# A change to a kernel

A Trainium2 kernel in raw Bass. Each change is traced through the code before it is run; then its result is given, and at the end why.

## The inputs

From the reference program:

~~~python
D_MODEL = 1024
BATCH = 1
SEQ = 256
DEPTH = 2
DEC_BATCH = 8
DEC_SEQ = 8
PAST_LEN = 2048
PAGE_SIZE = 128
POOL_GROUPS = 4
POOL_GROUP_DIM = 128
POOL_WIDTH = POOL_GROUPS * POOL_GROUP_DIM
POOL_WINDOWS = (2, 4, 8, 16)
POOL_BUF = max(POOL_WINDOWS) - 1
POOL_OUT_GROUP = D_MODEL // POOL_GROUPS
CONV_WIDTH = 512
CONV_KERNEL = 31
CONV_BUF = CONV_KERNEL - 1
DN_HEADS = 4
DN_DK = 128
DN_DV = 128
DN_QK = DN_HEADS * DN_DK
DN_V = DN_HEADS * DN_DV
QKV_WIDTH = 2 * DN_QK + DN_V
SHORT_KERNEL = 4
SHORT_BUF = SHORT_KERNEL - 1
CHUNK = 64
N_BRANCH = 3
POOL_OFF = 0
CONV_A_OFF = POOL_OFF + POOL_WIDTH
CONV_B_OFF = CONV_A_OFF + CONV_WIDTH
QKV_OFF = CONV_B_OFF + CONV_WIDTH
Z_OFF = QKV_OFF + QKV_WIDTH
DNA_OFF = Z_OFF + DN_V
DNB_OFF = DNA_OFF + DN_HEADS
GATE_OFF = DNB_OFF + DN_HEADS
IN_COLS = GATE_OFF + N_BRANCH * D_MODEL
D_FF = 2816
N_EXPERTS = 8
TOP_K = 2
D_FF_EXPERT = 1408
N_DENSE = (DEPTH + 1) // 2
N_MOE = DEPTH // 2
DEEPNORM_ALPHA = (2 * DEPTH) ** 0.25
~~~

The reference program's inputs, by name, type and shape:

~~~text
x_prompt: float32 [1, 256, 1024]
x_sample: float32 [8, 8, 1024]
state_pool: float32 [2, 8, 15, 512]
state_conv: float32 [2, 8, 30, 512]
state_qkv_conv: float32 [2, 8, 3, 1536]
state_delta: float32 [2, 8, 4, 128, 128]
w_in: float32 [2, 1024, 6664]
w_pool: float32 [2, 4, 128, 256]
pool_scale: float32 [2, 1024]
w_dw: float32 [2, 31, 512]
b_dw: float32 [2, 512]
conv_ln_g: float32 [2, 512]
conv_ln_b: float32 [2, 512]
w_conv_out: float32 [2, 512, 1024]
w_short: float32 [2, 4, 1536]
a_log: float32 [2, 4]
dt_bias: float32 [2, 4]
dn_norm_g: float32 [2, 128]
w_dn_out: float32 [2, 512, 1024]
w_out: float32 [2, 1024, 1024]
ln1_g: float32 [2, 1024]
ln1_b: float32 [2, 1024]
ffn_wg: float32 [1, 1024, 2816]
ffn_wu: float32 [1, 1024, 2816]
ffn_wd: float32 [1, 2816, 1024]
w_router: float32 [1, 1024, 8]
b_router: float32 [1, 8]
moe_wg: float32 [1, 8, 1024, 1408]
moe_wu: float32 [1, 8, 1024, 1408]
moe_wd: float32 [1, 8, 1408, 1024]
ln2_g: float32 [2, 1024]
ln2_b: float32 [2, 1024]
~~~

## The kernel

This version passes the check below. Parts that the changes do not touch are left out, as marked.

~~~python
import numpy as np
DEPTH, D, SEQ, NSEQ, TS = 2, 1024, 256, 8, 8
T = SEQ + NSEQ * TS
KT = D // 128
H = 4
CK, SK_, PB = 31, 4, 15
CB, SB = CK - 1, SK_ - 1
FT = 11
NE = 8
CAP = 128
ALPHA = (2 * DEPTH) ** 0.25
CHUNK = 64
# ... lines 13 to 16 left out
FUNIT = FT * 128
# ... lines 18 to 22 left out
U_YP = U_G + N_G
# ... lines 24 to 28 left out
NOUT = 6 + 1 + H
FU = 2 * FT + 8
MG, MU, MD = 8, 8, FT
MN = MG + MU + MD
# ... lines 33 to 39 stand in the diff
               ("dn_g", 1), ("ln1_g", 8), ("ln1_b", 8), ("ln2_g", 8), ("ln2_b", 8), ("a_log", 4), ("dt", 4)):
    PAR[_n] = (_at, _w)
    _at += _w
NPAR = _at
CON = {}
_at = 0
# ... lines 46 to 52 stand in the diff
def build(nc, io):
    import concourse.bass as bass
    from concourse import mybir
    from contextlib import ExitStack
# ... lines 57 to 59 left out
    with ctx:
        base = (nc.sbuf_base + 31) // 32 * 32
        def size(shape):
            return (int(np.prod(shape[1:])) * 4 + 31) // 32 * 32
        def lay(at, *plan):
            out = []
            for name, shape, dt in plan:
                assert base + at + size(shape) <= nc.sbuf_usable_end, (name, base + at + size(shape))
                out.append(nc.alloc_sbuf_tensor_at(name, shape, dt, offset=base + at))
# ... lines 69 to 75 stand in the diff
            ("raw", [128, 3, 2, UNIT], f32),
            ("Wh", [128, 3, UNIT], f32r), ("Wl", [128, 3, UNIT], f32r),
            ("wab", [128, KT, 8], f32), ("wrt", [128, KT, NE], f32), ("brt", [128, NE], f32),
            ("sq", [128, 2, T], f32), ("std", [128, T], f32), ("rstd", [128, T], f32),
            ("ab", [128, 3, 8], f32),
            ("sc", [128, 9, 3, 4], f32),
# ... lines 82 to 88 stand in the diff
        (cxp, cxs, pxp, pxs, E1) = lay(EXT, ("cxp", [128, H, CB + SEQ], f32), ("cxs", [128, H, NSEQ, CB + TS], f32),
                                       ("pxp", [128, H, PB + SEQ], f32), ("pxs", [128, H, NSEQ, PB + TS], f32))
        (Ss, E2) = lay(EXT, ("Ss", [128, H, NSEQ, 128], f32))
        (qxp, qxs, qh, qT, kT, vT, Z, S, oT, tp, ts, TEMP) = lay(
# ... lines 93 to 103 left out
        (vblk, _) = lay(E3 - size([1, 2, T]) - 4 * size([1, H, 128]), ("vblk", [64, NSEQ, 128], f32))
        (pw, _) = lay(max(E1, E2), ("pw", [128, 2, PB + SEQ], f32))
# ... lines 106 to 111 left out
        (gexp, _) = lay(HT, ("gexp", [128, NE, 128], f32))
        (mraw, mh, ml, sg1, ACC) = lay(TOP, ("mraw", [128, MRAW, FUNIT], f32), ("mh", [128, MS, FUNIT], f32r),
                                       ("ml", [128, MS, FUNIT], f32r), ("sg1", [128, FUNIT], f32))
        assert ACC == HT + 2 * size([128, FT, T])
        (yh0, yl0, yh1, rk, rc, _) = lay(ACC + size([128, KT, T]), ("yh0", [128, D], f32r), ("yl0", [128, D], f32r),
                                         ("yh1", [128, D], f32r), ("rk", [128, 5, 3, NE], f32), ("rc", [128, 2, 3, NE, NE], f32))
        (yl1, _) = lay(SQAT, ("yl1", [128, D], f32r))
        assert size([1, D]) <= size([1, KT, NE]) + size([1, NE]) + size([1, 2, T]) + size([1, T])
        yh, yl = (yh0, yh1), (yl0, yl1)
        (sqx, _) = lay(sum(size(s) for s in ([1, NCON], [1, DEPTH, NPAR], [1, KT, T])), ("sqx", [128, KT, T], f32))
        XS = sum(size(s) for s in ([1, NCON], [1, DEPTH, NPAR], [1, KT, T]))
        (xeh, xel, xth, xtl, hTh, hTl, PT, Pm, E7) = lay(
            XS, ("xeh", [128, 2, KT, 2 * CAP], f32r), ("xel", [128, KT, 2 * CAP], f32r),
            ("xth", [128, 3, D], f32r), ("xtl", [128, 3, D], f32r),
# ... lines 126 to 131 stand in the diff
        def C(name, rows=128):
            o, w = CON[name]
            return con[0:rows, o:o + w]
        def ones(rows=128, n=128):
            return C("ones", rows).broadcast_to([rows, n])
        def picked(i):
            o, _ = CON["pick"]
# ... lines 139 to 141 left out
        def P(l, name, i=0):
            o, _ = PAR[name]
# ... lines 144 to 148 left out
        xa_in, xb_in, par_in, con_in, qh_in = sem("xa_in"), sem("xb_in"), sem("par_in"), sem("con_in"), sem("qh_in")
        state_in, ss_in, out_done = sem("state_in"), sem("ss_in"), sem("out_done")
        raw_in = [sem(f"raw_in{i}") for i in range(3)]
        w_hi, w_lo, unit_done = sem("w_hi"), sem("w_lo"), sem("unit_done")
        evict_act, evict_dve = sem("evict_act"), sem("evict_dve")
        hist_zero, vch, ach = sem("hist_zero"), sem("vch"), sem("ach")
        qc_done, qt_done, qs_done, sqr_done = sem("qc_done"), sem("qt_done"), sem("qs_done"), sem("sqr_done")
        ssq_done, nrm_root, nrm_inv = sem("ssq_done"), sem("nrm_root"), sem("nrm_inv")
        tails_done = sem("tails_done")
        ab_done, ab_copied, ab_act, ab_dve = sem("ab_done"), sem("ab_copied"), sem("ab_act"), sem("ab_dve")
        glu_done, conv_dve, tap_made, tap_added, z_done, d_made = sem("glu_done"), sem("conv_dve"), sem("tap_made"), sem("tap_added"), sem("z_done"), sem("d_made")
        ln_sum, ln_cent, ln_sq, ln_sqs = sem("ln_sum"), sem("ln_cent"), sem("ln_sq"), sem("ln_sqs")
        ln_std, ln_norm, aff_done, caff_done = sem("ln_std"), sem("ln_norm"), sem("aff_done"), sem("caff_done")
        yp_seen = sem("yp_seen")
        csig, csilu = sem("csig"), sem("csilu")
        split_hi, split_lo = sem("split_hi"), sem("split_lo")
        yp_done, mix_done = sem("yp_done"), sem("mix_done")
        dmm, d_act, d_dve = sem("dmm"), sem("d_act"), sem("d_dve")
        gb_made, dif_made, kdec_made, eg_made = sem("gb_made"), sem("dif_made"), sem("kdec_made"), sem("eg_made")
        arg_made, dec_made, xy0_made = sem("arg_made"), sem("dec_made"), sem("xy0_made")
        s_zero, rms_sq, rms_sum, rms_inv, o_made = sem("s_zero"), sem("rms_sq"), sem("rms_sum"), sem("rms_inv"), sem("o_made")
        vblk_made = sem("vblk_made")
        fraw_in = [sem(f"fraw_in{i}") for i in range(5)]
        f_hi, f_lo, f_done = sem("f_hi"), sem("f_lo"), sem("f_done")
        f_silu, f_uev, f_dev, f_h = sem("f_silu"), sem("f_uev"), sem("f_dev"), sem("f_h")
        f_hhi, f_hlo, acc_init = sem("f_hhi"), sem("f_hlo"), sem("acc_init")
        rt_done, rt_top, rt_exp, gx_made, gb_done, gb_copied = (
            sem("rt_done"), sem("rt_top"), sem("rt_exp"), sem("gx_made"), sem("gb_done"), sem("gb_copied"))
        xsum, asum, fsum, acc_summed = sem("xsum"), sem("asum"), sem("fsum"), sem("acc_summed")
        ab_made, ab_moved, rt_made, rt_moved = sem("ab_made"), sem("ab_moved"), sem("rt_made"), sem("rt_moved")
# ... lines 179 to 186 stand in the diff
        acc_ready = sem("acc_ready")
        block = ctx.enter_context(nc.Block())
        def rows(t):
            return 128 if t < 2 else 64
        def cols(t):
            return slice(128 * t, 128 * t + rows(t))
# ... lines 193 to 252 left out
        def tap_at(l, i, k):
            return (l * (4 - PTAP) + i - PTAP) * CK + k + 1
        def e_range(l):
# ... lines 256 to 266 stand in the diff
        def overflow(eng):
            eng.wait_ge(flag_made, 1)
            return eng.value_load(flag[0:1, 0:1], min_val=0, max_val=1) > 0
# ... lines 270 to 328 left out
        def _(sp):
# ... lines 330 to 336 left out
            def load_experts(l):
                lo, hi = e_range(l)
                with sp.Fori(lo, hi) as e:
                    for i in range(FU):
                        sp.wait_ge(f_lo, e * FU + (i + 1))
                        k = KT if i < 2 * FT else FT
                        if l == 0:
                            o = i * UNIT if i < 2 * FT else 2 * FT * UNIT + (i - 2 * FT) * FUNIT
                            src = io["w_ffn"][bass.ds(e, 1), :, o:o + k * 128].rearrange("e p n -> p (e n)")
                            dst = fraw[:, i % 5, 0:k * 128]
                        else:
# ... lines 348 to 353 left out
                            dst = fraw[:, i % 5, 0:k * 128].rearrange("p (k n) -> p k n", n=128)
                        sp.dma_start(dst, src).then_inc(fraw_in[i % 5], 16)
            sp.dma_start(X[:, 0:4, :], io["x"][:, 0:4, :]).then_inc(xa_in, 16)
            for l in range(DEPTH):
# ... lines 358 to 365 left out
                if l == 0:
                    for dst, src in ((con[:, :], io["con"]), (wrt[:, :, :], io["w_router"]), (brt[:, :], io["b_router"])):
                        sp.dma_start(dst, src).then_inc(con_in, 16)
                for dst, src in ((wab[:, :, :], io["w_ab"][l]), (cxs[:, :, :, :], io["st_conv"][l]),
                                 (pxs[:, :, :, :], io["st_pool"][l])):
                    sp.dma_start(dst, src).then_inc(state_in, 16)
                for b in range(2, NB):
                    load_block(l, b)
                    if b == (U_G + 20) // 2:
# ... lines 375 to 377 left out
                        for dst, src in ((io["o_conv_p"][l], cxp[:, :, SEQ:]), (io["o_conv_s"][l], cxs[:, :, :, :]),
                                         (io["o_pool_p"][l], pxp[:, :, SEQ:]), (io["o_pool_s"][l], pxs[:, :, :, :]),
                                         (io["o_qkv_p"][l], tp[:, :, :]), (io["o_qkv_s"][l], ts[:, :, :, :])):
                            sp.dma_start(dst, src).then_inc(out_done, 16)
# ... lines 382 to 396 left out
                else:
                    for n in range(MT):
                        if n >= MRAW:
                            sp.wait_ge(*m_rest(n - MRAW))
                        e, i = divmod(n, MN)
                        o = min(i, MG + MU) * FUNIT + max(i - MG - MU, 0) * D
                        sp.dma_start(mraw[:, n % MRAW, 0:mwidth(i)], io["w_moe"][e, :, o:o + mwidth(i)])\
                            .then_inc(m_raw[n % MRAW], 16)
                    with sp.If(overflow(sp)):
                        sp.wait_ge(m_acc, 4 * NE)
                        load_experts(l)
            for m in range(0, KT, 2):
                sp.wait_ge(aff_done, shifts(DEPTH, 1) - KT + m + 2)
                sp.dma_start(io["y"][:, m:m + 2, :], X[:, m:m + 2, :]).then_inc(out_done, 16)
            sp.wait_ge(out_done, (NOUT * DEPTH + KT // 2) * 16)
        @block.gpsimd
        def _(pool):
            def expert_rests(l):
                with pool.Fori(*e_range(l)) as e:
                    for i in range(FU):
                        w = UNIT if i < 2 * FT else FUNIT
                        pool.wait_ge(f_hi, e * FU + (i + 1))
                        pool.tensor_tensor(fl[:, i % 3, 0:w], fraw[:, i % 5, 0:w],
                                           fh[:, i % 3, 0:w].bitcast(f32), ALU.subtract).then_inc(f_lo, 1)
            def sums(ready, n0, done, d0):
                for m in range(1, KT):
# ... lines 423 to 425 left out
                    pool.tensor_tensor(rstd[:, :], acc[:, 0, :] if m == 1 else rstd[:, :], acc[:, m, :], ALU.add)\
                        .then_inc(done, 1)
                pool.wait_ge(done, d0 + KT - 1)
            def tap(l, i, k):
                if k == 0:
                    return
                n = tap_at(l, i, k)
# ... lines 433 to 438 stand in the diff
                    pool.wait_ge(split_lo, x_split(l))
                for z in (cxp[:, :, 0:CB], pxp[:, :, 0:PB], qxp[:, :, 0:SB], ab[:, :, :]):
                    pool.memset(z, 0.0).then_inc(hist_zero, 1)
                for kind, x in STEPS:
                    if kind == "ptap":
                        tap(l, *x)
                    elif kind == "unit" and x > U_WO:
                        m = x - U_WO
                        pool.wait_ge(*evicted(l, FIRST[x]))
                        if m > 1:
                            pool.wait_ge(xsum, l * (KT - 1) + m - 1)
                        pool.tensor_tensor(rstd[:, :], X[:, 0, :] if m == 1 else rstd[:, :], X[:, m, :], ALU.add)\
                            .then_inc(xsum, 1)
                if l == 0:
# ... lines 453 to 465 stand in the diff
                        sums(f_dev, 8 + 8 * (1 + NE), fsum, 0)
                pool.sem_inc(acc_summed, 1)
        @block.scalar
        def _(act):
# ... lines 470 to 474 left out
            def head(n):
# ... lines 476 to 482 left out
                act.activation(Wh[:, n % 3, :], raw[:, b % 3, u % 2, :], ACT.Copy).then_inc(w_hi, 1)
            def unit(l, u):
# ... lines 485 to 489 left out
                if u < U_AB:
# ... lines 491 to 501 left out
                    act.activation(ts[:, u, :, :], sa[:, :, TS - SB:TS], ACT.Copy).then_inc(tails_done, 1)
                    act.activation(qxp[:, u % 2, SB:], pr, ACT.Copy)
                    act.activation(qxs[:, u % 2, :, SB:], sa, ACT.Copy).then_inc(evict_act, 1)
                elif u < U_POOL:
                    i = (u - U_AB) // 2
                    if (u - U_AB) % 2 == 0:
                        act.activation(cxp[:, i, CB:], pr, ACT.Copy, scale=0.5)
                        act.activation(cxs[:, i, :, CB:], sa, ACT.Copy, scale=0.5).then_inc(evict_act, 1)
# ... lines 510 to 513 left out
                elif u < U_Z:
                    act.activation(pxp[:, u - U_POOL, PB:], pr, ACT.Copy)
                    act.activation(pxs[:, u - U_POOL, :, PB:], sa, ACT.Copy).then_inc(evict_act, 1)
# ... lines 517 to 538 left out
            def tap(l, i, k):
# ... lines 540 to 545 left out
                dst = cacc[:, i, :] if k == 0 else G[:, 20 + n % 4, :]
# ... lines 547 to 557 left out
            def qact(l, i):
                dst = (qT, kT, vT)[i // 4][:, i % 4, :]
# ... lines 560 to 562 left out
                act.activation(yb[:, i % 2, :], dst, ACT.Tanh, scale=0.5).then_inc(qt_done, 1)
                if i < 8:
# ... lines 565 to 567 left out
                    act.activation(sq[:, i % 2, :], dst, ACT.Square).then_inc(sqr_done, 1)
# ... lines 569 to 639 left out
            def delta(l, t, name):
# ... lines 641 to 668 left out
                elif name == "NT":
                    act.activation(NT[0:r, :, 0:r], b4[0:r], ACT.Copy).then_inc(inc, 1)
                elif name == "u":
                    if t < 2:
                        act.activation(uu[:, :, :], b4, ACT.Copy).then_inc(inc, 1)
                    else:
                        act.activation(uu[:, :, 0:r], b4, ACT.Copy).then_inc(inc, 1)
                elif name == "w":
                    act.activation(wT[:, :, 0:r], b4, ACT.Copy).then_inc(inc, 1)
                elif name == "v":
                    act.activation(vn[0:r, :, :], b[0:r, :].rearrange("p (h n) -> p h n", h=H), ACT.Copy).then_inc(inc, 1)
# ... lines 680 to 691 left out
            def rms(l, h):
                act.wait_ge(o_made, l * 4 + h + 1)
                act.activation(Xh[:, 4 + h, :], oT[:, h, :], ACT.Copy).then_inc(split_hi, 1)
            def mix(l, m):
                act.wait_ge(mix_done, l * 8 + m + 1)
                act.activation(Mh[:, m, :], G[:, m, :], ACT.Copy).then_inc(split_hi, 1)
            def fhead(e, i):
# ... lines 699 to 701 left out
                act.activation(fh[:, i % 3, 0:w], fraw[:, i % 5, 0:w], ACT.Copy).then_inc(f_hi, 1)
            def ffn(l):
                lo, hi = e_range(l)
                def hhead(e, j):
# ... lines 706 to 709 left out
                    act.activation(Hh[:, j, :], hf[:, j % 2, :], ACT.Copy).then_inc(f_hhi, 1)
# ... lines 711 to 731 left out
            def router(l):
                act.wait_ge(rt_made, 1)
                act.activation(std[0:8, :], PS[6][0:8, 0:T], ACT.Copy).then_inc(rt_moved, 1)
# ... lines 735 to 741 left out
            def mhead(n):
                w = mwidth(n % MN)
                act.wait_ge(*m_loaded(n))
                if n >= MS:
                    act.wait_ge(m_done, n - MS + 1)
                act.activation(mh[:, n % MS, 0:w], mraw[:, n % MRAW, 0:w], ACT.Copy).then_inc(m_hi, 1)
            def experts():
# ... lines 749 to 756 left out
                mhead(3)
                for n in range(6):
                    act.wait_ge(m_g, n + 1)
# ... lines 760 to 770 stand in the diff
                        act.wait_ge(m_sc, 8 * (e // 2))
                    for c in range(2):
                        act.activation(yh[e % 2][:, 512 * c:512 * c + 512], PS[6 + c][:, :], ACT.Copy, scale=gslot[:, e:e + 1])\
                            .then_inc(m_yhi, 1)
                for n in range(MT):
                    e, i = divmod(n, MN)
                    if i == 0 and e:
# ... lines 778 to 798 stand in the diff
                            act.activation(hTh[:, 4 * c:4 * c + k, :],
# ... lines 800 to 806 stand in the diff
                    act.wait_ge(xa_in if m < 4 else xb_in, 16)
                act.activation(Xh[:, m, :], X[:, m, :], ACT.Copy).then_inc(split_hi, 1)
                if m % 4 == 3:
                    head(m // 4)
            for l in range(DEPTH):
# ... lines 812 to 840 left out
                else:
                    router(l)
                    experts()
                    with act.If(overflow(act)):
                        act.wait_ge(m_acc, 4 * NE)
                        for m in range(KT):
                            act.activation(Xh[:, m, :], X[:, m, :], ACT.Copy).then_inc(split_hi, 1)
# ... lines 848 to 851 left out
        def _(pe):
# ... lines 853 to 856 left out
            def part(l, u, p):
# ... lines 858 to 862 left out
                if u < U_YP or u >= U_WO:
                    xh, xl = (Xh, Xl) if u < U_YP else (Mh, Ml)
                    if p == 0:
                        bank_free(pe, l, g)
                    for k in (2 * p, 2 * p + 1):
                        if u == 0:
                            pe.wait_ge(split_lo, x_split(l) - KT + k + 1)
# ... lines 870 to 1083 left out
            def experts():
# ... lines 1085 to 1090 left out
                for s in range(3):
                    ins = pe.matmul(PS[7][:, 32:40], ones(rows(s)), rk[0:rows(s), 3, s, :], start=(s == 0), stop=(s == 2))
                ins.then_inc(pos_done, 1)
                def gather(bank, src, pair, n):
                    for k in range(2):
                        f = 256 * n + 128 * k
                        for t in range(3):
                            ins = pe.matmul(bank[:, 256 * k:256 * k + 256], src[0:rows(t), t, f:f + 128],
# ... lines 1099 to 1116 stand in the diff
                    for j in range(2):
                        for t in range(3):
                            ins = pe.transpose(PS[3 + j][:, cols(t)], Pm[0:rows(t), e // 2 % 2, t, j, :].bitcast(f32),
                                               C("ident", rows(t))[:, 0:rows(t)])
                    ins.then_inc(m_pt, 1)
# ... lines 1122 to 1128 stand in the diff
                    o = PS[6 + m % 2][:, 0:T]
                    for j in range(2):
                        pe.matmul(o, yl[j][:, c], PT[:, j, :], start=(j == 0), stop=False)
                        ins = pe.matmul(o, yh[j][:, c], PT[:, j, :], start=False, stop=(j == 1))
                    ins.then_inc(m_sc, 1)
                def wide(n, banks, w, xh, xl, first, last):
                    pe.wait_ge(*m_rest(n))
                    for c in range(len(banks)):
                        v = min(512, w - 512 * c)
                        o = banks[c][:, 0:v]
                        s = slice(512 * c, 512 * c + v)
                        pe.matmul(o, xl, mh[:, n % MS, s], start=first, stop=False)
# ... lines 1141 to 1146 stand in the diff
                    if n >= 2:
                        pe.wait_ge(xt_dve, n - 1 if n < 4 else 6)
                    gather(PS[(7, 6, 0, 1, 2, 3, 4, 5)[n]], xth if n < 4 else xtl, 0, n % 4)
                for e in range(NE):
                    h = slice(CAP * (e % 2), CAP * (e % 2) + CAP)
                    if e <= NE - 2:
                        pe.wait_ge(m_xea, XA0 + 2 * e)
                        pe.wait_ge(m_xev, XV0 + 2 * e)
# ... lines 1155 to 1198 stand in the diff
                        wide(e * MN + MG + MU + k, PS[6:8], D, hTh[:, k, :], hTl[:, k, :], k == 0, k == MD - 1)
                for m in range(8):
                    scatter(NE // 2 - 1, m)
            def ffn(l):
                lo, hi = e_range(l)
                with pe.Fori(lo, hi) as e:
                    for i in range(FU):
# ... lines 1206 to 1215 left out
                        n, xh, xl = (KT, Xh, Xl) if i < 2 * FT else (FT, Hh, Hl)
# ... lines 1217 to 1251 left out
        def _(dve):
# ... lines 1253 to 1261 left out
            def qconv(l, i):
                dst = (qT, kT, vT)[i // 4][:, i % 4, :]
# ... lines 1264 to 1281 left out
            def qact(l, i):
                dst = (qT, kT, vT)[i // 4][:, i % 4, :]
# ... lines 1284 to 1287 left out
            def glu(l, i):
# ... lines 1289 to 1291 left out
                dve.scalar_tensor_tensor(out=cxs[:, i, :, CB:], in0=seqs(std[:, SEQ:T]), scalar=1.0,
                                         in1=cxs[:, i, :, CB:], op0=ALU.add, op1=ALU.mult).then_inc(glu_done, 1)
            def z_silu(l, i):
                dve.wait_ge(*evicted(l, U_Z + i))
                dve.scalar_tensor_tensor(out=Z[:, i, :], in0=sq[:, i % 2, :], scalar=1.0, in1=Z[:, i, :],
                                         op0=ALU.add, op1=ALU.mult).then_inc(z_done, 1)
# ... lines 1298 to 1426 left out
            def delta(l, t, name):
# ... lines 1428 to 1440 left out
                if name[0] == "n":
                    i = int(name[1])
                    dst = (qT if i < 4 else kT)[:, i % 4, :]
# ... lines 1444 to 1487 left out
                elif name == "A":
                    link(dve.tensor_tensor(decT[0:r, :, 0:r], decT[0:r, :, 0:r], over(C("cum_" + p, r), H), ALU.mult))
                    dve.wait_ge(*read(l, 0, "n3"))
                    dst = eg[:, :, :] if t < 2 else wT[:, :, 64:128]
# ... lines 1492 to 1496 left out
                    link(dve.tensor_tensor(XX[0:r, :, 0:r], XX[0:r, :, 0:r], over(C("ident", r)[:, 0:r], H), ALU.add))
                    dve.wait_ge(*read(l, t, "NT"))
                    link(dve.tensor_tensor(YY[0:r, :, 0:r], NT[0:r, :, 0:r], lev(0, "lev0t"), ALU.mult))
                    dve.tensor_tensor(YY[0:r, :, 0:r], YY[0:r, :, 0:r], over(C("ident", r)[:, 0:r], H), ALU.add)\
# ... lines 1501 to 1551 left out
            def wrest(n):
# ... lines 1553 to 1557 left out
                dve.tensor_tensor(Wl[:, n % 3, :], raw[:, b % 3, u % 2, :],
                                  Wh[:, n % 3, :].bitcast(f32), ALU.subtract).then_inc(w_lo, 1)
            def part(l, u, p):
# ... lines 1561 to 1564 left out
                for m in (2 * p, 2 * p + 1):
                    dve.wait_ge(*evicted(l, FIRST[U_YP] + m))
                    dve.scalar_tensor_tensor(out=G[:, m, :], in0=G[:, m, :], scalar=1.0, in1=yb[:, m % 2, :],
                                             op0=ALU.add, op1=ALU.mult).then_inc(yp_done, 1)
            def branch(l, u, gate0, last_branch):
# ... lines 1570 to 1572 left out
                for i in range(2):
                    g = FIRST[u] + i
                    m = 2 * (u - (U_YD if last_branch else U_YC)) + i
                    dve.scalar_tensor_tensor(out=tt[:, i, :], in0=G[:, gate0 + m, :], scalar=1.0, in1=gbank(l, g)[:, 0:T],
                                             op0=ALU.add, op1=ALU.mult).then_inc(evict_dve, 1)
# ... lines 1578 to 1583 left out
            def mix(l, m):
                dve.wait_ge(split_hi, split(l, "m", m))
                dve.tensor_tensor(Ml[:, m, :], G[:, m, :], Mh[:, m, :].bitcast(f32), ALU.subtract).then_inc(split_lo, 1)
            def unit(l, u):
# ... lines 1588 to 1593 left out
                elif u >= U_WO:
                    m = u - U_WO
                    dve.wait_ge(unit_done, l * NU + u + 1)
                    dve.scalar_tensor_tensor(out=X[:, m, :], in0=X[:, m, :], scalar=2 * ALPHA, in1=gbank(l, FIRST[u])[:, 0:T],
                                             op0=ALU.mult, op1=ALU.add).then_inc(evict_dve, 1)
            def ffn(l):
                lo, hi = e_range(l)
                def rest(e, j):
                    dve.wait_ge(f_hhi, e * FT + (j + 1))
                    dve.tensor_tensor(Hl[:, j, :], hf[:, j % 2, :], Hh[:, j, :].bitcast(f32), ALU.subtract).then_inc(f_hlo, 1)
                dve.wait_ge(acc_init, 1 if l == 0 else 3)
                with dve.Fori(lo, hi) as e:
# ... lines 1606 to 1619 left out
                    for m in range(8):
                        dve.wait_ge(f_done, e * FU + (3 + 2 * FT + m + 1))
                        dve.wait_ge(f_dev, e * 8 + (m + 1))
                        dve.tensor_tensor(acc[:, m, :], acc[:, m, :], PS[(2 * FT + m) % 6][:, 0:T], ALU.add).then_inc(f_dev, 1)
                dve.wait_ge(f_dev, 8 + 8 * hi)
            def router(l):
# ... lines 1626 to 1643 left out
                dve.tensor_tensor(ex, lg, mx.broadcast_to([128, 3, NE]), ALU.subtract).then_inc(rt_top, 1)
            def gate_weights():
# ... lines 1646 to 1651 left out
                ins = dve.tensor_tensor(gate[:, :, 0:NE], ex, den.broadcast_to([128, 3, NE]), ALU.mult)
                ins.then_inc(gate_made, 1)
                dve.wait_ge(gate_made, 1)
            def gates_everywhere():
                for t in range(3):
                    if t:
# ... lines 1658 to 1673 stand in the diff
                    link(dve.tensor_tensor(posm[0:r, t, 0:NE], PS[7][0:r, 8 * t:8 * t + 8], rk[0:r, 3, t, :], ALU.mult))
                    link(dve.tensor_scalar(posm[0:r, t, 0:NE], posm[0:r, t, 0:NE], 1.0, None, ALU.subtract))
                link(dve.tensor_reduce(rk[:, 1, 0, 0:1], PS[7][:, 32:40], AX.X, ALU.max))
                dve.tensor_scalar(flag[:, :], rk[:, 1, 0, 0:1], CAP + 0.5, None, ALU.is_gt).then_inc(flag_made, 1)
                def places(e):
                    for t in range(3):
# ... lines 1680 to 1689 stand in the diff
                        s = slice(512 * c, 512 * c + 512)
                        dve.scalar_tensor_tensor(out=yl[e % 2][:, s], in0=PS[6 + c][:, :], scalar=gslot[:, e:e + 1],
                                                 in1=yh[e % 2][:, s].bitcast(f32), op0=ALU.mult, op1=ALU.subtract).then_inc(m_ylo, 1)
                def add(pair, m):
                    dve.wait_ge(m_sc, 8 * pair + m + 1)
                    dve.tensor_tensor(acc[:, m, :], acc[:, m, :], PS[6 + m % 2][:, 0:T], ALU.add).then_inc(m_acc, 1)
                places(0)
                places(1)
                for q in range(6):
# ... lines 1699 to 1701 left out
                    dve.tensor_tensor(xtl[0:rows(t), t, s], PS[q][0:rows(t), :], xth[0:rows(t), t, s].bitcast(f32),
                                      ALU.subtract).then_inc(xt_dve, 1)
                gate_weights()
                for n in (6, 7):
                    dve.wait_ge(m_g, n + 1)
                    dve.tensor_copy(xel[:, 2 * n - 8:2 * n - 6, :], PS[n - 2][:, :].rearrange("p (k n) -> p k n", k=2))\
                        .then_inc(m_xev, 1)
                acc_start(l)
                dve.wait_ge(acc_init, 2)
                for n in range(MT):
# ... lines 1712 to 1742 stand in the diff
                dve.wait_ge(m_acc, 4 * NE)
            for m in range(KT):
                dve.wait_ge(split_hi, m + 1)
                dve.tensor_tensor(Xl[:, m, :], X[:, m, :], Xh[:, m, :].bitcast(f32), ALU.subtract).then_inc(split_lo, 1)
# ... lines 1747 to 1749 left out
            for l in range(DEPTH):
# ... lines 1751 to 1794 left out
                else:
                    router(l)
                    experts(l)
                    with dve.If(overflow(dve)):
                        dve.wait_ge(asum, 2 * (KT - 1))
# ... lines 1800 to 1808 left out
def _constants():
    i, j = np.arange(128)[:, None], np.arange(128)[None, :]
    out = np.zeros((128, NCON), np.float32)
    def put(name, a):
        o, w = CON[name]
        out[:a.shape[0], o:o + w] = a.reshape(a.shape[0], w)
    put("ident", (i == j).astype(np.float32))
    put("ones", np.ones((128, 1), np.float32))
    put("pick", np.tile((np.arange(15) == 7).astype(np.float32), (128, 1)))
    for p, n, c in (("p", 128, CHUNK), ("s", 64, TS)):
        a, b = i[:n], j[:, :n]
        same = a // c == b // c
        put("cum_" + p, (same & (a <= b)).astype(np.float32))
        put("blk_" + p, same.astype(np.float32))
        put("strict_" + p, (same & (a > b)).astype(np.float32))
        put("ind_" + p, (a // c == np.arange(8)[None]).astype(np.float32))
    lev = [((i >> (s + 1)) == (j >> (s + 1))) & ((i >> s) & 1 == 1) & ((j >> s) & 1 == 0) for s in range(6)]
    put("lev", np.stack(lev, 1).astype(np.float32))
# ... lines 1827 to 1832 stand in the diff
def _tiles(a):
    return np.moveaxis(a.reshape(a.shape[:-1] + (-1, 128)), -1, 0)
def kernel(**inputs):
# ... lines 1836 to 1838 left out
    a = {k: np.asarray(v) for k, v in inputs.items()}
# ... lines 1840 to 1908 left out
~~~

## The check

Each version is built for the chip and then run in the instruction-level simulator with its race detector on. The run must end, and the outputs must be finite and agree with the reference within bounds. A version can fail by a data race, a semaphore race, a deadlock, NaN or inf, wrong values, a read of memory that it has not written, or a refusal by the build. The simulator fills memory that was never written with NaN and refuses most reads of bytes that still belong to an earlier tile. The race detector takes semaphore waits and drains, with what follows from them, as order. Queue order serves between TensorE's matmuls and transposes, except in the row-tile case below; on another engine it does not order a compute instruction's write after an earlier compute instruction's read, whatever the distance. It also counts as data races, when nothing orders them, two engines on one PSUM bank and 32-partition quadrant, reads included; two matmuls from different row tiles of one tiling mode into one bank and quadrant; and two Pool instructions in which different Q7 cores both read or both write the same 16 partitions, the cores being counted from each operand's start partition. A wait on an engine's compute instruction covers its earlier compute instructions. Most reads of SBUF or PSUM bytes last written under another tensor's name are refused, padding included.

## Change 1, to the kernel above

~~~diff
--- before.py
+++ after.py
@@ -33,7 +33,6 @@
 MT = NE * MN
 MRAW, MS = 7, 4
 SCAT = 3
-MPOOL = (3, 6, 9, 12, 19, 22, 25)
 PAR = {}
 _at = 0
 for _n, _w in (("w_dw", 4 * CK), ("b_dw", 4), ("cg", 4), ("cb", 4), ("w_short", 12 * SK_), ("pscale", 8),
@@ -46,7 +45,7 @@
 for _n, _w in (("ident", 128), ("ones", 1), ("pick", 15), ("cum_p", 128), ("blk_p", 128), ("strict_p", 128), ("cum_s", 64),
                ("blk_s", 64), ("strict_s", 64), ("ind_p", 8), ("ind_s", 8), ("lev", 6 * 128), ("lev0t", 128),
                ("invcnt", 64), ("before", 64),
-               ("upto", 128), ("slot", 128)):
+               ("upto", 128), ("slot", 128), ("tok", 3)):
     CON[_n] = (_at, _w)
     _at += _w
 NCON = _at
@@ -69,7 +68,7 @@
                 at += size(shape)
             return out + [at]
         (con, par, X, Xh, Xl, raw, Wh, Wl, wab, wrt, brt, sq, std, rstd, ab, sc, gs, tmp3, gate, posm,
-         gslot, flag, warm, TOP) = lay(
+         gslot, flag, warm, row, TOP) = lay(
             0, ("con", [128, NCON], f32), ("par", [128, DEPTH, NPAR], f32),
             ("X", [128, KT, T], f32),
             ("Xh", [128, KT, T], f32r), ("Xl", [128, KT, T], f32r),
@@ -82,7 +81,8 @@
             ("gs", [128, 4, 8], f32),
             ("tmp3", [128, 3, 3, 4], f32),
             ("gate", [128, 3, NE + 1], f32), ("posm", [128, 3, NE + 1], f32),
-            ("gslot", [128, NE], f32), ("flag", [128, 1], mybir.dt.int32), ("warm", [1, 1], f32))
+            ("gslot", [128, NE], f32), ("flag", [128, 1], mybir.dt.int32), ("warm", [1, 1], f32),
+            ("row", [128, NE], mybir.dt.int32))
         SQAT = sum(size(s) for s in ([1, NCON], [1, DEPTH, NPAR], [1, KT, T], [1, KT, T], [1, KT, T], [1, 3, 2, UNIT],
                                      [1, 3, UNIT], [1, 3, UNIT], [1, KT, 8]))
         (G, EXT) = lay(TOP, ("G", [128, 24, T], f32))
@@ -126,6 +126,8 @@
             ("hTh", [128, FT, CAP], f32r), ("hTl", [128, FT, CAP], f32r),
             ("PT", [CAP, 2, T], f32r), ("Pm", [128, 2, 3, 2, CAP], f32r))
         assert E7 <= XS + 2 * size([1, KT, T]) + 12 * UNIT * 4
+        (xg, xs, _) = lay(XS + size([1, 2, KT, 2 * CAP]) + size([1, KT, 2 * CAP]), ("xg", [128, 3, D], f32), ("xs", [128, 3, D], f32))
+        x_tok = nc.dram_tensor("x_tok", (T + 1, D), f32).ap()
         PS = [ctx.enter_context(nc.psum_tensor(f"ps{i}", [128, 512], f32)) for i in range(8)]
         def sem(name):
             return ctx.enter_context(nc.semaphore(name))
@@ -179,8 +181,10 @@
         pos_done, flag_made, gate_made = sem("pos_done"), sem("flag_made"), sem("gate_made")
         xt_mm, xt_act, xt_dve = sem("xt_mm"), sem("xt_act"), sem("xt_dve")
         m_raw = [sem(f"m_raw{i}") for i in range(MRAW)]
-        m_hi, m_lop, m_lod, m_done = sem("m_hi"), sem("m_lop"), sem("m_lod"), sem("m_done")
-        m_p, m_pt, m_ptc, m_gs = sem("m_p"), sem("m_pt"), sem("m_ptc"), sem("m_gs")
+        m_hi, m_lo, m_done, m_up = sem("m_hi"), sem("m_lo"), sem("m_done"), sem("m_up")
+        m_p, m_pt, m_ptc, m_gs, m_gsc, m_row = sem("m_p"), sem("m_pt"), sem("m_ptc"), sem("m_gs"), sem("m_gsc"), sem("m_row")
+        tok_zero, tok_sum, tok_out = sem("tok_zero"), sem("tok_sum"), sem("tok_out")
+        xg_in = [sem(f"xg_in{j}") for j in range(2)]
         m_g, m_xea, m_xev = sem("m_g"), sem("m_xea"), sem("m_xev")
         m_silu, m_h, m_t, m_thi, m_tlo = sem("m_silu"), sem("m_h"), sem("m_t"), sem("m_thi"), sem("m_tlo")
         m_yhi, m_ylo, m_sc, m_acc = sem("m_yhi"), sem("m_ylo"), sem("m_sc"), sem("m_acc")
@@ -256,11 +260,8 @@
             return (0, 2) if l == 0 else (2, 2 + NE)
         def mwidth(i):
             return FUNIT if i < MG + MU else D
-        def pooled(n):
-            return n % MN in MPOOL
         def m_rest(n):
-            mine = pooled(n)
-            return (m_lop if mine else m_lod), sum(pooled(v) == mine for v in range(n + 1))
+            return m_lo, n + 1
         def m_loaded(n):
             return m_raw[n % MRAW], (n // MRAW + 1) * 16
         XA0, XV0 = 6, 2
@@ -433,6 +434,28 @@
                 pool.wait_ge(tap_made, n)
                 pool.wait_ge(tap_added, n - 1)
                 pool.tensor_tensor(cacc[:, i, :], cacc[:, i, :], G[:, 20 + n % 4, :], ALU.add).then_inc(tap_added, 1)
+            def token_rows():
+                pool.wait_ge(m_g, 8)
+                pool.memset(xg[64:65, 2, :], 0.0).then_inc(tok_zero, 1)
+                pool.wait_ge(tok_zero, 1)
+                for t in range(3):
+                    r = rows(t)
+                    pool.tensor_tensor(xs[0:r, t, :], xtl[0:r, t, :].bitcast(f32), xth[0:r, t, :].bitcast(f32),
+                                       ALU.add).then_inc(tok_sum, 1)
+                pool.dma_start(x_tok[0:1, :], xg[64:65, 2, :]).then_inc(tok_out, 16)
+                for t in range(3):
+                    pool.wait_ge(tok_sum, t + 1)
+                    pool.dma_start(x_tok[1 + 128 * t:1 + 128 * t + rows(t), :], xs[0:rows(t), t, :])\
+                        .then_inc(tok_out, 16)
+                pool.wait_ge(tok_out, 64)
+            def fetch(pair):
+                pool.wait_ge(m_row, pair)
+                if pair > 1:
+                    pool.wait_ge(m_g, 8 + 2 * (2 * pair - 2))
+                for j in range(2):
+                    pool.indirect_dma_start(xg[:, j, :], None, x_tok[:, :],
+                                            bass.IndirectOffsetOnAxis(ap=row[:, 2 * pair + j:2 * pair + j + 1], axis=0))\
+                        .then_inc(xg_in[j], 16)
             pool.sem_inc(f_lo, 5)
             for l in range(DEPTH):
                 if l:
@@ -453,13 +476,9 @@
                     expert_rests(l)
                     sums(f_dev, 8 + 8, asum, 0)
                 else:
-                    for n in range(MT):
-                        if not pooled(n):
-                            continue
-                        w = mwidth(n % MN)
-                        pool.wait_ge(m_hi, n + 1)
-                        pool.tensor_tensor(ml[:, n % MS, 0:w], mraw[:, n % MRAW, 0:w],
-                                           mh[:, n % MS, 0:w].bitcast(f32), ALU.subtract).then_inc(m_lop, 1)
+                    token_rows()
+                    for pair in range(1, NE // 2):
+                        fetch(pair)
                     sums(m_acc, 4 * NE - 8, asum, KT - 1)
                     with pool.If(overflow(pool)):
                         expert_rests(l)
@@ -760,11 +779,10 @@
                     dst = xeh[:, 0, 2 * n:2 * n + 2, :] if n < 4 else xel[:, 2 * n - 8:2 * n - 6, :]
                     act.activation(dst, PS[(7, 6, 0, 1, 2, 3)[n]][:, :].rearrange("p (k n) -> p k n", k=2), ACT.Copy)\
                         .then_inc(m_xea, 1)
-                def gathered(e, n):
-                    act.wait_ge(m_g, 8 + 4 * e + n + 1)
-                    dst = xel[:, 2 * n:2 * n + 2, :] if e % 2 else xeh[:, (e // 2 + 1) % 2, 2 * n:2 * n + 2, :]
-                    act.activation(dst, PS[(7, 6, 0, 1)[n]][:, :].rearrange("p (k n) -> p k n", k=2), ACT.Copy)\
-                        .then_inc(m_xea, 1)
+                def turned(e, n):
+                    act.wait_ge(m_g, 8 + 2 * e + n + 1)
+                    act.activation(xeh[:, 0, 4 * n:4 * n + 4, CAP * (e % 2):CAP * (e % 2) + CAP],
+                                   PS[n][:, :].rearrange("p (k n) -> p k n", k=4), ACT.Copy).then_inc(m_xea, 1)
                 def y_head(e):
                     act.wait_ge(m_done, (e + 1) * MN)
                     if e >= 2:
@@ -778,21 +796,20 @@
                         y_head(e - 1)
                     if n and n + 3 < MT:
                         mhead(n + 3)
+                    if (i == 4 and e == 0) or (i == 7 and e % 2 == 0 and e < NE - 2):
+                        p = 0 if i == 4 else e // 2 + 1
+                        act.wait_ge(m_gs, p + 1)
+                        act.activation(gslot[:, 2 * p:2 * p + 2], PS[3][:, 0:4:2], ACT.Copy).then_inc(m_gsc, 1)
                     if i == MG - 1:
                         act.wait_ge(m_done, e * MN + MG)
                         for c in range(3):
                             w = min(512, FUNIT - 512 * c)
                             act.activation(sg1[:, 512 * c:512 * c + w], PS[c][:, 0:w], ACT.Silu).then_inc(m_silu, 1)
-                    if i == 4 and e % 2 == 0:
-                        act.wait_ge(m_gs, e // 2 + 1)
-                        act.activation(gslot[:, e:e + 2], PS[3][:, 0:2], ACT.Copy).then_inc(m_ptc, 1)
                     if i == 4 and e % 2:
                         act.wait_ge(m_pt, e // 2 + 1)
                         for j in range(2):
                             act.activation(PT[:, j, :], PS[3 + j][:, 0:T], ACT.Copy).then_inc(m_ptc, 1)
                     if i == MG + MU - 1:
-                        if e < NE - 2:
-                            gathered(e, 0)
                         for c in range(3):
                             k = min(4, FT - 4 * c)
                             act.wait_ge(m_t, e * 3 + (c + 1))
@@ -800,7 +817,8 @@
                                            PS[3 + c][:, 0:128 * k].rearrange("p (k n) -> p k n", k=k), ACT.Copy)\
                                 .then_inc(m_thi, 1)
                         if e < NE - 2:
-                            gathered(e, 2)
+                            turned(e, 0)
+                            turned(e, 1)
                 y_head(NE - 1)
             for m in range(KT):
                 if m % 4 == 0:
@@ -1099,18 +1117,24 @@
                                             Pm[0:rows(t), pair % 2, t, :, :].rearrange("p a n -> p (a n)"),
                                             start=(t == 0), stop=(t == 2))
                     ins.then_inc(m_g, 1)
-                def gather_next(e, n):
-                    gather(PS[(7, 6, 0, 1)[n]], xtl if e % 2 else xth, e // 2 + 1, n)
-                def slots(e):
+                def turn_next(e, n):
+                    for k in range(4):
+                        f = 512 * n + 128 * k
+                        ins = pe.transpose(PS[n][:, 128 * k:128 * k + 128], xg[:, e % 2, f:f + 128], C("ident"))
+                    ins.then_inc(m_g, 1)
+                def slots(e, p):
                     if e:
                         pe.wait_ge(m_tlo, 3 * e)
-                    pe.wait_ge(m_p, e + 2)
-                    if not e:
+                    pe.wait_ge(m_p, 2 * p + 2)
+                    if p < 2:
                         pe.wait_ge(gate_made, 1)
+                    if p == 1:
+                        pe.wait_ge(m_gsc, 1)
                     for j in range(2):
+                        i = 2 * p + j
                         for t in range(3):
-                            ins = pe.matmul(PS[3][:, j:j + 1], Pm[0:rows(t), e // 2 % 2, t, j, :].bitcast(f32),
-                                            gate[0:rows(t), t, e + j:e + j + 1], start=(t == 0), stop=(t == 2))
+                            ins = pe.matmul(PS[3][:, 2 * j:2 * j + 2], Pm[0:rows(t), p % 2, t, j, :].bitcast(f32),
+                                            gate[0:rows(t), t, i:NE + 1:NE - i], start=(t == 0), stop=(t == 2))
                     ins.then_inc(m_gs, 1)
                 def places_turned(e):
                     pe.wait_ge(m_tlo, 3 * e)
@@ -1122,7 +1146,7 @@
                 def scatter(pair, m):
                     if m == 0:
                         pe.wait_ge(m_ylo, 4 * pair + 4)
-                        pe.wait_ge(m_ptc, 3 * pair + 3)
+                        pe.wait_ge(m_ptc, 2 * pair + 2)
                     elif m > 1:
                         pe.wait_ge(m_acc, 8 * pair + m - 1)
                     c = slice(128 * m, 128 * m + 128)
@@ -1141,6 +1165,22 @@
                         pe.matmul(o, xh, ml[:, n % MS, s], start=False, stop=False)
                         ins = pe.matmul(o, xh, mh[:, n % MS, s], start=False, stop=last)
                     ins.then_inc(m_done, 1)
+                def last_up(e, rows_, xs):
+                    for k in rows_:
+                        pe.wait_ge(*m_rest(e * MN + MG + k))
+                    for c in range(3):
+                        v = min(512, FUNIT - 512 * c)
+                        o = PS[3 + c][:, 0:v]
+                        s = slice(512 * c, 512 * c + v)
+                        for k in rows_:
+                            n, (xh, xl) = e * MN + MG + k, xs(k)
+                            pe.matmul(o, xl, mh[:, n % MS, s], start=False, stop=False)
+                            pe.matmul(o, xh, ml[:, n % MS, s], start=False, stop=False)
+                            ins = pe.matmul(o, xh, mh[:, n % MS, s], start=False, stop=(k == MU - 1))
+                            if c == 2:
+                                ins.then_inc(m_done, 1)
+                        if c < 2:
+                            ins.then_inc(m_up, 1)
                 pe.wait_ge(m_p, 2)
                 pe.wait_ge(xt_act, 6)
                 for n in range(8):
@@ -1155,44 +1195,42 @@
                     if e:
                         pe.wait_ge(m_silu, e * 3)
                     def fed(k):
-                        return xeh[:, e // 2 % 2, k, h], xel[:, k, h]
+                        return xeh[:, 0, k, h], xel[:, k, h]
                     for k in range(8 + SCAT):
                         if k < MG:
                             wide(e * MN + k, PS[0:3], FUNIT, *fed(k), k == 0, k == MG - 1)
                         else:
-                            if k == MG:
-                                pe.wait_ge(m_ptc, 3 * (e // 2) + (3 if e % 2 else 1))
+                            if k == MG and e % 2:
+                                pe.wait_ge(m_ptc, 2 * (e // 2) + 2)
+                            elif k == MG and e < NE - 2:
+                                pe.wait_ge(m_gsc, e // 2 + 2)
+                                pe.wait_ge(m_row, e // 2 + 1)
                             wide(e * MN + k, PS[3:6], FUNIT, *fed(k - MG), k == MG, False)
-                        if k == 2:
-                            if e % 2:
-                                places_turned(e)
-                            else:
-                                slots(e)
+                        if k == 2 and e % 2:
+                            places_turned(e)
+                        if k == 2 and e == 0:
+                            slots(0, 0)
+                        if k == 6 and e % 2 == 0 and e < NE - 2:
+                            slots(e, e // 2 + 1)
                         if k >= SCAT and e and e % 2 == 0:
                             scatter(e // 2 - 1, k - SCAT)
-                    for k in range(SCAT, MU):
-                        wide(e * MN + MG + k, PS[3:6], FUNIT, *fed(k), False, k == MU - 1)
-                    if e < NE - 2:
-                        pe.wait_ge(m_p, 2 * (e // 2) + 4)
-                        pe.wait_ge(m_ylo, 2 * e)
-                        pe.wait_ge(m_acc, 8 * (e // 2))
-                        gather_next(e, 0)
-                        gather_next(e, 1)
+                    for k in range(SCAT, MU - 2):
+                        wide(e * MN + MG + k, PS[3:6], FUNIT, *fed(k), False, False)
+                    last_up(e, (MU - 2, MU - 1), fed)
                     for c in range(3):
+                        if c == 2 and e < NE - 2:
+                            pe.wait_ge(m_silu, e * 3 + 3)
+                            pe.wait_ge(xg_in[e % 2], 16 * (e // 2 + 1))
+                            turn_next(e, 0)
                         pe.wait_ge(m_h, e * 3 + (c + 1))
                         for k in range(4 * c, min(4 * c + 4, FT)):
                             ins = pe.transpose(PS[3 + c][:, 128 * (k % 4):128 * (k % 4) + 128], sg1[:, 128 * k:128 * k + 128],
                                                C("ident"))
                         ins.then_inc(m_t, 1)
                     if e < NE - 2:
-                        pe.wait_ge(m_silu, e * 3 + 3)
-                        gather_next(e, 2)
-                        gather_next(e, 3)
-                        pe.wait_ge(m_xea, XA0 + 2 * e + 1)
-                        pe.wait_ge(m_xev, XV0 + 2 * e + 1)
-                    else:
-                        pe.wait_ge(m_ylo, 2 * e)
-                        pe.wait_ge(m_acc, 8 * (e // 2))
+                        turn_next(e, 1)
+                    pe.wait_ge(m_ylo, 2 * e)
+                    pe.wait_ge(m_acc, 8 * (e // 2))
                     for k in range(MD):
                         if k % 4 == 0:
                             pe.wait_ge(m_tlo, e * 3 + (k // 4 + 1))
@@ -1658,16 +1696,14 @@
                         dve.wait_ge(gb_done, 2 * t)
                     dve.tensor_copy(gexp[:, :, :], along(gate[:, t, 0:NE], 128)).then_inc(gx_made, 1)
             def mlo(n):
-                if pooled(n):
-                    return
                 w = mwidth(n % MN)
                 dve.wait_ge(m_hi, n + 1)
                 dve.tensor_tensor(ml[:, n % MS, 0:w], mraw[:, n % MRAW, 0:w],
-                                  mh[:, n % MS, 0:w].bitcast(f32), ALU.subtract).then_inc(m_lod, 1)
+                                  mh[:, n % MS, 0:w].bitcast(f32), ALU.subtract).then_inc(m_lo, 1)
             def experts(l):
                 mlo(2)
                 dve.wait_ge(pos_done, 1)
-                dve.memset(gate[:, :, NE:], 0.0)
+                dve.tensor_copy(gate[:, :, NE], C("tok"))
                 link(dve.memset(posm[:, :, :], -1.0))
                 for t in range(3):
                     r = rows(t)
@@ -1680,10 +1716,14 @@
                         ins = dve.tensor_scalar(Pm[:, e // 2 % 2, t, e % 2, :], C("slot"), posm[:, t, e:e + 1], None,
                                                 ALU.is_equal)
                     ins.then_inc(m_p, 1)
-                def gathered(e, n):
-                    dve.wait_ge(m_g, 8 + 4 * e + n + 1)
-                    dst = xel[:, 2 * n:2 * n + 2, :] if e % 2 else xeh[:, (e // 2 + 1) % 2, 2 * n:2 * n + 2, :]
-                    dve.tensor_copy(dst, PS[(7, 6, 0, 1)[n]][:, :].rearrange("p (k n) -> p k n", k=2)).then_inc(m_xev, 1)
+                def turned(e, n):
+                    dve.wait_ge(m_xea, XA0 + 2 * e + n + 1)
+                    own = slice(CAP * (e % 2), CAP * (e % 2) + CAP)
+                    dve.tensor_tensor(xel[:, 4 * n:4 * n + 4, own], PS[n][:, :].rearrange("p (k n) -> p k n", k=4),
+                                      xeh[:, 0, 4 * n:4 * n + 4, own].bitcast(f32), ALU.subtract).then_inc(m_xev, 1)
+                def slot_rows(p):
+                    dve.wait_ge(m_gsc, p + 1)
+                    dve.tensor_copy(row[:, 2 * p:2 * p + 2], PS[3][:, 1:4:2]).then_inc(m_row, 1)
                 def y_rest(e):
                     for c in range(2):
                         dve.wait_ge(m_yhi, 2 * e + c + 1)
@@ -1712,31 +1752,37 @@
                     e, i = divmod(n, MN)
                     if i == 0 and e:
                         y_rest(e - 1)
-                    if n + 3 < MT:
+                    if n + 3 < MT and i != MG + MU - 1:
                         mlo(n + 3)
                     if SCAT <= i < SCAT + 8 and e and e % 2 == 0:
                         add(e // 2 - 1, i - SCAT)
-                    if i in (5, 7) and e % 2 == 0 and e < NE - 2:
+                    if i in (3, 4) and e % 2 == 0 and e < NE - 2:
                         if e:
                             dve.wait_ge(m_pt, e // 2)
-                        places(e + 2 + (i - 5) // 2)
+                        places(e + 2 + i - 3)
+                    if i == 7 and e % 2 == 0 and e < NE - 2:
+                        slot_rows(e // 2 + 1)
                     if i == MG + MU - 1:
                         dve.wait_ge(m_silu, e * 3 + 3)
-                        dve.wait_ge(m_done, e * MN + MG + MU)
                         for c in range(3):
+                            if c < 2:
+                                dve.wait_ge(m_up, 2 * e + c + 1)
+                            else:
+                                dve.wait_ge(m_done, e * MN + MG + MU)
                             w = min(512, FUNIT - 512 * c)
                             s = slice(512 * c, 512 * c + w)
                             dve.tensor_tensor(sg1[:, s], sg1[:, s], PS[3 + c][:, 0:w], ALU.mult).then_inc(m_h, 1)
-                        if e < NE - 2:
-                            gathered(e, 1)
                         for c in range(3):
+                            if c == 1:
+                                mlo(n + 3)
                             k = min(4, FT - 4 * c)
                             dve.wait_ge(m_thi, e * 3 + (c + 1))
                             dve.tensor_tensor(hTl[:, 4 * c:4 * c + k, :],
                                               PS[3 + c][:, 0:128 * k].rearrange("p (k n) -> p k n", k=k),
                                               hTh[:, 4 * c:4 * c + k, :].bitcast(f32), ALU.subtract).then_inc(m_tlo, 1)
                         if e < NE - 2:
-                            gathered(e, 3)
+                            turned(e, 0)
+                            turned(e, 1)
                 y_rest(NE - 1)
                 for m in range(8):
                     add(NE // 2 - 1, m)
@@ -1827,6 +1873,7 @@
     put("lev0t", lev[0].T.astype(np.float32))
     put("invcnt", np.tile(np.concatenate([1.0 / np.minimum(np.arange(16) + 1, w) for w in WINDOWS]).astype(np.float32), (128, 1)))
     put("upto", (i <= j).astype(np.float32))
+    put("tok", i + 128 * np.arange(3)[None, :] + 1)
     put("slot", np.tile(np.arange(128, dtype=np.float32), (128, 1)))
     put("before", np.tile((np.arange(NE)[None, :] < np.arange(NE)[:, None]).astype(np.float32).ravel(), (128, 1)))
     return out
~~~

### Trace

1. Hunks in order.
- `MPOOL` removed; constant "tok" (3 columns); new SBUF tile `row` (int32); `xg`, `xs` laid over the `xth`/`xtl` region; DRAM tensor `x_tok`.
- Semaphores: `m_lo` replaces `m_lop`/`m_lod`; new `m_up`, `m_gsc`, `m_row`, `tok_zero`, `tok_sum`, `tok_out`, `xg_in[0..1]`.
- Pool: `token_rows` and `fetch` replace the pooled rests.
- ACT: `turned` reads PS[0], PS[1]; the `gslot` copy reads `PS[3][:, 0:4:2]` and raises `m_gsc`.
- PE: `turn_next`, `slots(e, p)`, `last_up`, changed `m_ptc` counts, `fed` always on `xeh[:, 0]`.
- DVE: `mlo` for every n, token numbers into `gate[:, :, NE]`, `turned`, `slot_rows`, `places` moved to i = 3, 4.

2. Aliasing. `size([1, 2, KT, 2*CAP])` = 16384 B and `size([1, KT, 2*CAP])` = 8192 B, so `xg` starts where `xth` starts, both 3·1024·4 = 12288 B. `xs` lies exactly on `xtl`. Does a new write overtake PE's gather reads? `pool.wait_ge(m_g, 8)` stands first, and the eight initial gathers are the only remaining PE readers of `xth`/`xtl`. DVE's writes of `xtl` precede gather 4 through `pe.wait_ge(xt_dve, ... 6)`, and those writes read `xth` after ACT. Closed.

3. The zero row. `pool.memset(xg[64:65, 2, :], 0.0)` covers partition 64 of slice 2. `rows(2)` = 64, so the t = 2 add reads `xth[0:64, 2]` only and never touches those bytes. Start partition 64 is a quadrant boundary. The DMA to `x_tok[0:1]` follows `wait_ge(tok_zero, 1)` and reads under the name `xg`.

4. The three Pool adds. Each reads `xtl[0:r, t]`, `xth[0:r, t]` under their own names and writes `xs[0:r, t]` in place over `xtl`. All operands start at partition 0, so core k handles partitions 16k..16k+15 in all three, and the slices t are disjoint. The memset, whose core 0 counts from partition 64, is ordered by `tok_zero`. Each store waits `tok_sum ≥ t+1`. Four DMAs give `tok_out` = 64, and only the full 64 is awaited. Rows 0, 1–128, 129–256, 257–320 fill all T+1 = 321 rows.

5. `fetch`. Pair 1 writes `xg[:, 0]`, `xg[:, 1]` over `xth` after `tok_out ≥ 64`, which follows the adds. PE reads `xg[:, e % 2]` in `turn_next(e, 0..1)`, raising `m_g` to 10+2e. Pair 2 waits 8+2·2 = 12 (e = 1 done), pair 3 waits 16 (e = 3 done). PE waits `xg_in[e % 2] ≥ 16(e//2+1)`: e = 0, 1 need 16, e = 4, 5 need 48, one DMA in flight per semaphore.

6. `row`. `slot_rows(p)` runs for p = 1, 2, 3 at e = 0, 2, 4, writes columns 2p, 2p+1 and raises `m_row` to p, which `fetch(p)` awaits. Columns 0, 1 are never read. Indices are sums of one-hot × tok in fp32: 1..320, or 0 for an empty slot, the zero row.

7. The token copy. `dve.tensor_copy(gate[:, :, NE], C("tok"))` carries no increment. PE reads column NE through `gate[.., i:NE+1:NE-i]` (i = 0: columns 0, 8; i = 7: columns 7, 8) after `m_p` and `gate_made`, both raised by later DVE instructions, which cover it. `gate_weights` writes only `0:NE`. `slots(2, 2)` skips the `gate_made` wait that PE has already passed.

8. Bank PS[3] around `slots`.
- `slots(0, 0)` at k = 2, then ACT copy at i = 4 after `m_gs ≥ 1`, `m_gsc` = 1.
- `slots(0, 1)` at k = 6 waits `m_gsc ≥ 1`. ACT at i = 7 raises `m_gsc` = 2; DVE reads the bank after `m_gsc ≥ 2`.
- The up group at k = 8 waits `m_gsc ≥ e//2+2` and `m_row ≥ e//2+1`: 2, 1 for e = 0; 4, 3 for e = 4.
- `slots(2, 2)` waits `m_tlo ≥ 6`, the last readers of PS[3..5] for e = 1.
- e = 6, k = 8 has no such wait. Is DVE's `hTl` read of e = 5 ordered? PE's down rows of e = 5 waited `m_tlo` up to 18. Closed.
The j groups use disjoint columns and run one after the other, so `start` clears only bits of finished sums.

9. `m_ptc` now counts only the two `PT` copies per odd e: 2·(e//2)+2 and 2·pair+2 agree. `gslot` columns are each written once; `y_head(0)` follows the copy on ACT's own queue and waits `m_done ≥ 27`, which passes through PE's `m_gsc ≥ 2`. Expert 7's column rests on `m_gsc ≥ 4` at e = 4.

10. `Pm` reuse. `places(2), places(3)` at e = 0 write `Pm[:, 1]` fresh, `m_p` = 4. At e = 2, `places(4)` overwrites `Pm[:, 0]` after `m_pt ≥ 1`, which covers `places_turned(1)`, `slots(0,0)` and the gathers. At e = 4 `m_pt ≥ 2` does the same for `Pm[:, 1]`. PE needs `m_p ≥ 6` at k = 6 of e = 2; DVE passes `add(0,0)`, `add(0,1)` (scatters at k = 3, 4, needing `mlo` rows issued at i = 0, 1) first. No cycle.

11. `xeh`/`xel` overwrite. ACT's `turned(e, n)` writes half e % 2, which expert e read in gate and up rows. It waits `m_g ≥ 9+2e+n`, raised by transposes that follow `last_up(e)` on PE. DVE's `turned` waits `m_xea ≥ 7+2e+n`, so it reads PS[n] after ACT. Expert e+1 reads the other half. Expert e+2 needs `m_xea ≥ 6+2(e+2)-2`; the printed wait at e' asks 6+2e', that is `turned(e'-1, 1)`, which together with the `m_xev` wait also frees PS[0], PS[1] for its gate rows. At e' = 6: 18 and 14, both reached by e = 5. At e' = 7 no turn was made by e = 6, and `m_silu ≥ 21` frees the banks.

12. `turn_next` into PS[0], PS[1] follows `m_silu ≥ 3e+3`, the last reader. The removed `m_xea`/`m_xev` waits guarded PS[7], PS[6] against gathered copies that no longer exist. At e = 0 the initial gathers' copies are covered by waits 6 and 2. `m_ylo`, `m_acc` waits still precede the down rows.

13. `last_up`, rows 14 and 15. `m_up` rises twice per expert; DVE reads PS[3+c] after 2e+c+1, while PE writes the next bank. Both `m_done` increments come in c = 2, after all reads of that row's slot, so the count stays 27 per expert. Deadlock with MS = 4? `last_up` needs `m_lo` for rows 14, 15: `mhead(15)` at i = 12 waits row 11 done, fine. `mhead(18)` at i = 15 waits row 14 done, which `last_up` gives without ACT, before the `hTh` copies. DVE delays `mlo(18)` until after `hTl` c = 0; `m_lo` stays in order (17 at i = 14, 18, then 19 at i = 16). It writes `ml` slot 2 after `m_hi`, hence after row 14.

14. The overflow path and the builder's handling of a 128-index gather are not printed. SBUF growth is tens of bytes, and `SQAT` uses `NCON` symbolically.

15. Weighing. No certain fault follows from the printed lines. The riskiest accesses are the indirect gather over `xth`'s bytes, closed by `pool.wait_ge(tok_out, 64)` and `pool.wait_ge(m_g, 8 + 2 * (2 * pair - 2))`, and the three users of PS[3], closed by the `m_gsc`/`m_row` chain. The residual risk is a build refusal of a new operand form. The forecast is a pass.

Verdict before the run: it passes the check (chance of passing: 66 in 100).

### Result

The version passed the check. It also gave the right result on a Trainium2 chip.

## Why change 1 passed

A near version failed with a data race:

~~~text
RaceCondition: Serialization hazard (Pool instruction with Q7 core 0 writing SBUF partitions 64-79 then Pool instruction with Q7 core 4 writing SBUF partitions 64-79): the earlier instruction is Pool instruction #275 and engine Pool is only synchronized with Pool instructions through #274 when the current instruction issues; two Q7 cores both reading, or both writing, the same 16 SBUF partitions at the same time can corrupt data and hang the Pool engine (seen on trn2 hardware). Make the Pool engine wait for the earlier instruction's completion before it issues the current one.
Earlier instruction:
[cut]
~~~

From that version to this one:

~~~diff
--- before.py
+++ after.py
@@ -438,9 +438,9 @@
                 pool.wait_ge(m_g, 8)
                 pool.memset(xg[64:65, 2, :], 0.0).then_inc(tok_zero, 1)
+                pool.wait_ge(tok_zero, 1)
                 for t in range(3):
                     r = rows(t)
                     pool.tensor_tensor(xs[0:r, t, :], xtl[0:r, t, :].bitcast(f32), xth[0:r, t, :].bitcast(f32),
                                        ALU.add).then_inc(tok_sum, 1)
-                pool.wait_ge(tok_zero, 1)
                 pool.dma_start(x_tok[0:1, :], xg[64:65, 2, :]).then_inc(tok_out, 16)
                 for t in range(3):
~~~

The tightest place is the start of `token_rows`, where two Pool instructions reach the same partitions from different Q7 cores. `pool.memset(xg[64:65, 2, :], 0.0)` starts at partition 64. The check counts cores from each operand's start partition, so core 0 writes the group 64-79. The t = 0 add writes `xs[0:128, 0, :]` from partition 0, so core 4 writes 64-79. The rule comes from the check and the message: two cores must not both write, or both read, the same 16 partitions unordered, even when the bytes differ, as `xg` and `xs` do.

`pool.wait_ge(tok_zero, 1)`, placed before the loop of adds, keeps it right. In the near version it stood after the adds and guarded only the DMA to `x_tok[0:1, :]`. The message names core 0, then core 4, on 64-79, with Pool synchronized only through #274. #275 is likely the memset and the current instruction the t = 0 add; the text is cut.

The Trainium skill, GPSIMD Engine Reference, says consecutive Pool instructions are no barrier between cores. On trn2 this has been seen to corrupt data and hang the engine, as the message says; the near version on a chip: not run.

The trace in hindsight. The forecast was right, and step 4 decided it: "The memset, whose core 0 counts from partition 64, is ordered by `tok_zero`", which is the pair the near version broke. The counts recheck: `x_tok` rows 1+128+128+64 = 321, `tok_out` 4·16 = 64, `fetch` waits 12 and 16, `m_xea` reaching 18 and `m_xev` 14 after e = 5. Step 11 rested on the `m_g` wait in ACT's `turned`, which the diff prints; step 14 left the unprinted overflow path open. The result settles the doubt of step 14 over the gather and that of step 15: the build accepted the 128-index gather and the strided `gate` operand, and the chip run gave right values. Whether the overflow path ran is not shown.

To carry over. When a change adds consecutive Pool instructions whose operands start at different partitions, count the Q7 core from each start partition, find any 16-partition group that two cores both write or both read, and check that a wait from which the first instruction's completion follows, directly or through another engine, or an explicit drain stands before the second, even where the bytes are disjoint.
